# Ordering on the Vector engine in the pre-added weight sums of the last layer's seven-product feed-forward

A Trainium2 kernel in raw Bass, reviewed for correctness before it was run.

## The reference

~~~python
import math
import jax
import jax.numpy as jnp
from jax import lax
import numpy as np
D_MODEL = 1024
BATCH = 1
SEQ = 512
DEPTH = 2
N_HEADS = 8
Q_LORA = 256
KV_LORA = 128
QK_NOPE = 64
QK_ROPE = 32
QK_DIM = QK_NOPE + QK_ROPE
V_DIM = 64
ATTN_WIDTH = N_HEADS * V_DIM
ROPE_THETA = 10000.0
Q_BLOCK = 128
D_SSM = 512
GROUP_CH = 16
N_GROUPS = D_SSM // GROUP_CH
STATE = 64
DT_MIN = 0.001
DT_MAX = 0.1
D_FF = ((8 * D_MODEL + 3 * 256 - 1) // (3 * 256)) * 256
IN_COLS = Q_LORA + KV_LORA + QK_ROPE + D_SSM + 2 * D_MODEL
EPS = 1e-6
kernel_name = "mla_s5_gated_hybrid_encoder"
def _rmsnorm(x, g):
    xf = x.astype(jnp.float32)
    y = xf * lax.rsqrt(jnp.mean(xf * xf, axis=-1, keepdims=True) + EPS)
    return (y * g.astype(jnp.float32)).astype(x.dtype)
def _rope(x, cos, sin):
    half = x.shape[-1] // 2
    x1, x2 = x[..., :half], x[..., half:]
    c = cos[None, :, None, :].astype(x.dtype)
    s = sin[None, :, None, :].astype(x.dtype)
    return jnp.concatenate([x1 * c - x2 * s, x2 * c + x1 * s], axis=-1)
def _mla(cq, ckv, k_rope, cos, sin, q_lat_g, w_uq, kv_lat_g, w_uk, w_uv, q_norm_g, k_norm_g):
    bsz, seq, _ = cq.shape
    cq = _rmsnorm(cq, q_lat_g)
    ckv = _rmsnorm(ckv, kv_lat_g)
    q = (cq @ w_uq).reshape(bsz, seq, N_HEADS, QK_DIM)
    k_nope = (ckv @ w_uk).reshape(bsz, seq, N_HEADS, QK_NOPE)
    v = (ckv @ w_uv).reshape(bsz, seq, N_HEADS, V_DIM)
    k_r = jnp.broadcast_to(k_rope[:, :, None, :], (bsz, seq, N_HEADS, QK_ROPE))
    k = jnp.concatenate([k_nope, k_r], axis=-1)
    q = _rmsnorm(q, q_norm_g)
    k = _rmsnorm(k, k_norm_g)
    q = jnp.concatenate([q[..., :QK_NOPE], _rope(q[..., QK_NOPE:], cos, sin)], axis=-1)
    k = jnp.concatenate([k[..., :QK_NOPE], _rope(k[..., QK_NOPE:], cos, sin)], axis=-1)
    scale = 1.0 / math.sqrt(QK_DIM)
    n_blk = seq // Q_BLOCK
    qb = q.reshape(bsz, n_blk, Q_BLOCK, N_HEADS, QK_DIM).transpose(1, 0, 2, 3, 4)
    def attend(qi):
        s = jnp.einsum('bqhd,bkhd->bhqk', qi, k, preferred_element_type=jnp.float32) * scale
        p = jax.nn.softmax(s, axis=-1)
        return jnp.einsum('bhqk,bkhv->bqhv', p.astype(v.dtype), v)
    o = lax.map(attend, qb)
    return o.transpose(1, 0, 2, 3, 4).reshape(bsz, seq, ATTN_WIDTH)
def _scan_combine(left, right):
    a1, b1 = left
    a2, b2 = right
    return a1 * a2, a2 * b1 + b2
def _s5_bidir(u, lam_re, lam_im, log_dt, b_re, b_im, c_re, c_im, d_skip):
    bsz, seq, _ = u.shape
    uf = u.astype(jnp.float32)
    ug = uf.reshape(bsz, seq, N_GROUPS, GROUP_CH).astype(jnp.complex64)
    y = d_skip.astype(jnp.float32) * uf
    for direction in range(2):
        lam = lax.complex(lam_re[direction].astype(jnp.float32), lam_im[direction].astype(jnp.float32))
        dt = jnp.exp(log_dt[direction].astype(jnp.float32))[:, None]
        lam_bar = jnp.exp(lam * dt)
        bmat = lax.complex(b_re[direction].astype(jnp.float32), b_im[direction].astype(jnp.float32))
        b_bar = ((lam_bar - 1.0) / lam)[..., None] * bmat
        bu = jnp.einsum('bsgc,gpc->bsgp', ug, b_bar)
        a = jnp.broadcast_to(lam_bar[None, None], (1, seq, N_GROUPS, STATE))
        _, states = lax.associative_scan(_scan_combine, (a, bu), reverse=(direction == 1), axis=1)
        cmat = lax.complex(c_re[direction].astype(jnp.float32), c_im[direction].astype(jnp.float32))
        y = y + jnp.real(jnp.einsum('bsgp,gcp->bsgc', states, cmat)).reshape(bsz, seq, D_SSM)
    return y.astype(u.dtype)
def _swiglu(x, w_gate, w_up, w_down):
    return (jax.nn.silu(x @ w_gate) * (x @ w_up)) @ w_down
def setup_inputs(seed: int = 0) -> dict:
    key = jax.random.key(seed)
    ks = jax.random.split(key, 32)
    def nrm(k, shape, fan_in):
        return jax.random.normal(k, shape, jnp.float32) * (fan_in ** -0.5)
    def gain(k, shape):
        return 1.0 + 0.02 * jax.random.normal(k, shape, jnp.float32)
    L = DEPTH
    n_idx = jnp.arange(STATE, dtype=jnp.float32)
    lam_re = -0.5 + 0.01 * jax.random.normal(ks[15], (L, 2, N_GROUPS, STATE), jnp.float32)
    lam_im = math.pi * n_idx + 0.01 * jax.random.normal(ks[16], (L, 2, N_GROUPS, STATE), jnp.float32)
    log_dt = jax.random.uniform(ks[17], (L, 2, N_GROUPS), jnp.float32,
                                minval=math.log(DT_MIN), maxval=math.log(DT_MAX))
    return {
        "x": jax.random.normal(ks[0], (BATCH, SEQ, D_MODEL), jnp.float32),
        "norm1_g": gain(ks[1], (L, D_MODEL)),
        "w_in": nrm(ks[2], (L, D_MODEL, IN_COLS), D_MODEL),
        "q_lat_g": gain(ks[3], (L, Q_LORA)),
        "w_uq": nrm(ks[4], (L, Q_LORA, N_HEADS * QK_DIM), Q_LORA),
        "kv_lat_g": gain(ks[5], (L, KV_LORA)),
        "w_uk": nrm(ks[6], (L, KV_LORA, N_HEADS * QK_NOPE), KV_LORA),
        "w_uv": nrm(ks[7], (L, KV_LORA, N_HEADS * V_DIM), KV_LORA),
        "q_norm_g": gain(ks[8], (L, QK_DIM)),
        "k_norm_g": gain(ks[9], (L, QK_DIM)),
        "w_attn_up": nrm(ks[10], (L, ATTN_WIDTH, D_MODEL), ATTN_WIDTH),
        "ssm_lam_re": lam_re,
        "ssm_lam_im": lam_im,
        "ssm_log_dt": log_dt,
        "ssm_b_re": nrm(ks[11], (L, 2, N_GROUPS, STATE, GROUP_CH), 2 * GROUP_CH),
        "ssm_b_im": nrm(ks[12], (L, 2, N_GROUPS, STATE, GROUP_CH), 2 * GROUP_CH),
        "ssm_c_re": nrm(ks[13], (L, 2, N_GROUPS, GROUP_CH, STATE), 2 * STATE),
        "ssm_c_im": nrm(ks[14], (L, 2, N_GROUPS, GROUP_CH, STATE), 2 * STATE),
        "ssm_d": jax.random.normal(ks[18], (L, D_SSM), jnp.float32),
        "w_glu": nrm(ks[19], (L, D_SSM, 2 * D_MODEL), D_SSM),
        "w_o": nrm(ks[20], (L, D_MODEL, D_MODEL), D_MODEL),
        "norm2_g": gain(ks[21], (L, D_MODEL)),
        "w_ffn_gate": nrm(ks[22], (L, D_MODEL, D_FF), D_MODEL),
        "w_ffn_up": nrm(ks[23], (L, D_MODEL, D_FF), D_MODEL),
        "w_ffn_down": nrm(ks[24], (L, D_FF, D_MODEL), D_FF),
    }
def reference(x, norm1_g, w_in, q_lat_g, w_uq, kv_lat_g, w_uk, w_uv, q_norm_g, k_norm_g,
              w_attn_up, ssm_lam_re, ssm_lam_im, ssm_log_dt, ssm_b_re, ssm_b_im, ssm_c_re,
              ssm_c_im, ssm_d, w_glu, w_o, norm2_g, w_ffn_gate, w_ffn_up, w_ffn_down):
    seq = x.shape[1]
    inv_freq = 1.0 / (ROPE_THETA ** (jnp.arange(0, QK_ROPE, 2, dtype=jnp.float32) / QK_ROPE))
    ang = jnp.arange(seq, dtype=jnp.float32)[:, None] * inv_freq[None, :]
    cos, sin = jnp.cos(ang), jnp.sin(ang)
    o1 = Q_LORA
    o2 = o1 + KV_LORA
    o3 = o2 + QK_ROPE
    o4 = o3 + D_SSM
    o5 = o4 + D_MODEL
    for l in range(DEPTH):
        xn = _rmsnorm(x, norm1_g[l])
        proj = xn @ w_in[l]
        cq, ckv, k_rope = proj[..., :o1], proj[..., o1:o2], proj[..., o2:o3]
        u = proj[..., o3:o4]
        gate_a = jax.nn.sigmoid(proj[..., o4:o5])
        gate_b = jax.nn.sigmoid(proj[..., o5:])
        attn = _mla(cq, ckv, k_rope, cos, sin, q_lat_g[l], w_uq[l], kv_lat_g[l], w_uk[l],
                    w_uv[l], q_norm_g[l], k_norm_g[l])
        branch_a = attn @ w_attn_up[l]
        y = _s5_bidir(u, ssm_lam_re[l], ssm_lam_im[l], ssm_log_dt[l], ssm_b_re[l], ssm_b_im[l],
                      ssm_c_re[l], ssm_c_im[l], ssm_d[l])
        z = jax.nn.gelu(y) @ w_glu[l]
        branch_b = z[..., :D_MODEL] * jax.nn.sigmoid(z[..., D_MODEL:])
        x = x + (gate_a * branch_a + gate_b * branch_b) @ w_o[l]
        x = x + _swiglu(_rmsnorm(x, norm2_g[l]), w_ffn_gate[l], w_ffn_up[l], w_ffn_down[l])
    return x
_drawn_inputs = setup_inputs
def setup_inputs(seed=0):
    import zlib
    import numpy as np
    out = dict(_drawn_inputs(seed))
    spreads = {}
    factors = {'norm1_g': 7.756,
     'q_lat_g': 8.0,
     'kv_lat_g': 8.0,
     'q_norm_g': 8.0,
     'k_norm_g': 8.0,
     'ssm_lam_re': 8.0,
     'ssm_b_re': 3.269,
     'ssm_b_im': 3.287,
     'ssm_c_re': 3.261,
     'ssm_c_im': 3.247,
     'norm2_g': 2.679}
    for name, (base, spread) in spreads.items():
        noise = np.random.default_rng([zlib.crc32(name.encode()), seed]).standard_normal(out[name].shape)
        drawn = base * np.exp(spread * noise) if base else spread * noise
        out[name] = jnp.asarray(drawn.astype(out[name].dtype))
    for name, factor in factors.items():
        out[name] = (out[name] * factor).astype(out[name].dtype)
    return out
~~~

## The kernel before

This version failed with a data race:

~~~text
RaceCondition: Single-core race (core 0)
READ(wsum_146) without proper synchronization with prior op WRITE(wsum_146) which is DVE instruction #1152, but this READ is only synchronized with DVE instructions through #1151.
Prior Instruction I-6063 : DVE TensorTensor out=[dt.float32@wsum_146_set+512:[[2048, 128], [1, 512]]] in=[dt.float32@wsum_146_set:[[2048, 128], [1, 512]], dt.float32@stage_more_147_set+512:[[2048, 128], [1, 512]]] op=AluOpType.add  update:S[s12_ready]++1
Current Instruction I-6072 : DVE TensorTensor out=[dt.float32@wsum_146_set+1024:[[2048, 128], [1, 512]]] in=[dt.float32@wsum_146_set+512:[[2048, 128], [1, 512]], dt.float32@stage_more_147_set:[[2048, 128], [1, 512]]] op=AluOpType.add  update:S[s34_ready]++1
~~~

Parts that the change does not touch are left out, as marked.

~~~python
from contextlib import ExitStack
import numpy as np
import concourse.bass as bass
from concourse import mybir
ALU = mybir.AluOpType
ACT = mybir.ActivationFunctionType
AX = mybir.AxisListType
F32 = mybir.dt.float32
F32R = mybir.dt.float32r
P = 128
D_MODEL, SEQ, DEPTH = 1024, 512, 2
HEADS, QK, NOPE, ROPE, VD = 8, 96, 64, 32, 64
Q_LORA, KV_LORA = 256, 128
D_SSM, GCH, STATE = 512, 16, 64
D_FF = ((8 * D_MODEL + 3 * 256 - 1) // (3 * 256)) * 256
EPS = 1e-6
THETA = 10000.0
KT = D_MODEL // P
TT = SEQ // P
QC, LC = Q_LORA // P, (Q_LORA + KV_LORA) // P
LAT = Q_LORA + KV_LORA + ROPE
HALF = ROPE // 2
PAIRS = HEADS // 2
UNITS = 2 * TT
FB = D_FF // P
CHUNK = P // GCH
NCH = SEQ // CHUNK
BLOCKS = D_SSM // P
BG = P // GCH
PG = BG // 2
C8 = PG * 2
NPW = CHUNK + 1
KW = (2 * CHUNK - 1) * GCH
HC = D_MODEL // 2
S_U, S_LAT, S_GATE, S_ATT, S_UP, S_GLU, S_WO, S_FFN = 0, 4, 8, 24, 28, 32, 40, 48
HALVES = ((0, 11), (11, 11))
S_HALF = (S_FFN, S_FFN + 3 * 11)
S_DOWN = (S_FFN + 2 * 11, S_HALF[1] + 2 * 11)
HB = 11
RAW = S_GATE + 10
PREP_AT = tuple(10 + 5 * b for b in range(BLOCKS))
def down_slot(m, count):
    return min(count - 1, max(0, (count * (m + 2) - 1) // 8 - 2))
SLABS = S_DOWN[1] + 11
LAST = SLABS * (DEPTH - 1) + S_FFN
PARTS = ((0, 4), (4, 4), (8, 3))
QT = 4 * P
HTOK = SEQ // 2
X2, X1, X3, X5, X6, X7, X4 = range(7)
PRODUCTS = {"P2": (0, 0, X2), "P1": (0, 1, X1), "P5": (1, 0, X5), "P6": (1, 1, X6), "P3": (2, 0, X3),
# ... lines 51 to 63 left out
FAST = down_slab(len(PARTS) - 1, KT)
DONE = {}
# ... lines 66 to 73 left out
RING = 4
STAGES = 2
RAWS = 2 * RING
AHEAD = 3
C32 = BLOCKS * C8
PAR = 3 * C32 + 2 * C32 * GCH
DEEP = 3
STEPS = UNITS * PAIRS
UP_ORDER = [(c, k) for c in range(2) for k in range(PAIRS)]
QKV = 2 * (QK + NOPE + VD)
QKC = 2 * (QK + NOPE)
GCOLS = 2 * KT + LC
INT = 2 * C8 * P
CPN = 2 * C8 * NPW * GCH
TRN = 2 * C8 * NCH
CTD = CPN + TRN
SM_SCALE = 1.0 / float(np.sqrt(QK))
MAGIC = 12582912.0
TWO_PI = 2 * np.pi
PI_A, PI_B = 6.28125, 0.00193500518798828125
PI_C = TWO_PI - PI_A - PI_B
PI_IN = 3.1415925
def build(nc, xT, stream, gcols, gqk, grows, dskip, params, cmat, rope, ident_in, out):
    with ExitStack() as ctx:
        def sem(name):
            return ctx.enter_context(nc.semaphore(name))
        def sb(name, shape, dt=F32):
            return ctx.enter_context(nc.sbuf_tensor(name, shape, dt))
        X = sb("X", [P, KT, SEQ])
# ... lines 103 to 117 left out
        SS = sb("SS", [P, SEQ])
        RS = sb("RS", [P, SEQ])
# ... lines 120 to 126 left out
        KD = sb("KD", [P, 2, GCH])
        KR = sb("KR", [P, TT, ROPE])
# ... lines 129 to 132 left out
        ARENA = 109 * 1024
        ctx.enter_context(nc.sbuf_tensor("arena", [P, ARENA // 4 + 8], F32))
# ... lines 135 to 144 left out
        XGB = KT * SEQ * 4 * 2
# ... lines 146 to 149 left out
        BPI = [[nc.alloc_sbuf_tensor_at(f"BPI0{i}", [P, 2, C8, P], F32, offset=gates_at + (KT + 4 * i) * SEQ * 4)
# ... lines 151 to 182 left out
        RV = r.take("RV", [P, 2, C8 * NCH])
        RT = r.take("RT", [P, 2, C8 * NCH])
        r.at += 1024
        S = r.take("S", [P, 2, C8, NCH])
        LZ = r.take("LZ", [P, TT, LAT])
# ... lines 188 to 238 left out
        QW = r.take("QW", [P, TT, 2, QK])
        KW_ = r.take("KW_", [P, TT, 2, QK])
# ... lines 241 to 269 left out
        GX = r.take("GX", [P, 4, SEQ])
        XT = r.take("XT", [P, 2, 4, HTOK])
# ... lines 272 to 276 left out
        XH = nc.alloc_sbuf_tensor_at("XH", [P, 7, 4, HTOK], F32R, offset=gates_at)
# ... lines 278 to 284 left out
        u_scr = nc.dram_tensor("u_scr", [BLOCKS, CHUNK, P, NCH], F32).ap()
        y_scr = nc.dram_tensor("y_scr", [BLOCKS, CHUNK, P, NCH], F32).ap()
        in_scr = nc.dram_tensor("in_scr", [DEPTH, BLOCKS, P, INT], F32).ap()
        ctd_scr = nc.dram_tensor("ctd_scr", [DEPTH, BLOCKS, P, CTD], F32).ap()
        toep_scr = nc.dram_tensor("toep_scr", [DEPTH, BLOCKS, CHUNK, GCH, BG, P], F32).ap()
        ps = ctx.enter_context(nc.psum_tensor("ps", [P, 8, SEQ], F32))
# ... lines 291 to 416 left out
        V_BANK = (4, 2)
        LAT_BANK = ((2, 3, 4), (4, 5, 2))
        def gate_bank(l, g):
            return 4 + g % 2 if l and g in (2, 3) else g % 2
        TURN = ((0, 7), (2, 6), (1, 7), (3, 6))
        TURN_FIRST = ((0, 0), (2, 1), (1, 2), (3, 3))
# ... lines 423 to 1213 left out
        def _(dve):
            tt, ts, stt, cp = dve.tensor_tensor, dve.tensor_scalar, dve.scalar_tensor_tensor, dve.tensor_copy
            MUL, ADD, SUB = ALU.mult, ALU.add, ALU.subtract
# ... lines 1217 to 1346 left out
            def turns(l, ms):
                TR = TRa[l]
# ... lines 1349 to 1361 left out
            def output_powers(l, b, part):
                cols = slice(C8 * b, C8 * b + C8)
                CP = maps_of(CPp[l])
# ... lines 1365 to 1424 left out
            for l in range(0, DEPTH):
# ... lines 1426 to 1482 left out
                def states(b):
                    i = b % 2
                    TR = turns_of(CPTR[i])
# ... lines 1486 to 1572 left out
                    states(0)
                    gate(10)
                    remainder(S_GATE + 12)
                    states(1)
                    gate(11)
                    remainder(S_GATE + 13)
                    remainder(S_GATE + 14)
                    dve.wait_ge(in_stored[1], 32)
                    gate(12)
                    states(2)
                    gate(13)
                    remainder(S_GATE + 15)
                    states(3)
                    gate(14)
                    for c in range(LC):
                        turned_latents(c)
                    gate(15)
                else:
                    states(0)
                    gate(0)
                    latents()
                    gate(1)
                    states(1)
                    for g in (2, 3, 4):
                        gate(g)
                    states(2)
                    gate(5)
                    gate(6)
                    states(3)
                    gate(7)
                    turned_latents(0)
                    turned_latents(1)
                    gate(8)
                    turned_latents(2)
                    for g in range(9, 2 * KT):
                        gate(g)
                def squares(hp):
                    for t in range(TT):
                        i = hp * TT + t
                        o = ps[:, qkv_bank(i), 0:QKC]
                        dve.wait_ge(qkv_copied, PAIRS * TT * l + i + 1)
                        tt(qks[hp % 2][:, t, :], o, qkv[hp][:, t, 0:QKC], MUL).then_inc(qk_sq, 1)
                    dve.drain()
                def sums(hp):
                    q = qks[hp % 2]
                    if hp == 1:
                        dve.wait_ge(qk_sqa, TT * l + TT)
                    dve.tensor_reduce(ast[:, hp, 0, :], q[:, :, 0:2 * QK].rearrange("p t (h q) -> p t h q", h=2),
                                      AX.X, ADD)
                    dve.tensor_reduce(ast[:, hp, 1, :], q[:, :, 2 * QK:QKC].rearrange("p t (h q) -> p t h q", h=2),
                                      AX.X, ADD)
                    dve.drain()
                    k2 = ast[:, hp, 1, :].rearrange("p (t h) -> p t h", h=2)
                    tt(k2, k2, kss[:, :, None].broadcast_to([P, TT, 2]), ADD).then_inc(qk_ss, 1)
                def inverse(first, last):
                    dve.wait_ge(qk_rms, 3 * l + first + 1)
                    dve.reciprocal(ast[:, first:last], ast[:, first:last]).then_inc(qk_inv, 1)
                    dve.drain()
                def normed_keys(hp):
                    inv = ast[:, hp, 1, :].rearrange("p (t h) -> p t h", h=2)
                    tt(KW_[:, :, :, 0:NOPE], qkv[hp][:, :, 2 * QK:QKC].rearrange("p t (h q) -> p t h q", h=2),
                       inv[:, :, :, None].broadcast_to([P, TT, 2, NOPE]), MUL)
                    tt(KW_[:, :, :, NOPE:QK], KR[:, :, None, :].broadcast_to([P, TT, 2, ROPE]),
                       inv[:, :, :, None].broadcast_to([P, TT, 2, ROPE]), MUL).then_inc(k_normed, 1)
                def turned(hp, i):
                    n = PAIRS * l + hp
                    c, bank = (TURN if hp else TURN_FIRST)[i]
                    dve.wait_ge(qkTh_ready, 4 * n + (i + 1))
                    stt(qkTl[hp % 2][:, c, :], ps[0:QK, bank, :], gcol2[:, c // 2:c // 2 + 1],
                        qkTh[hp % 2][:, c, :].bitcast(F32), MUL, SUB).then_inc(qkT_ready, 1)
                def added(hp, h):
                    n = PAIRS * l + hp
                    half = slice(h * VD, (h + 1) * VD)
                    if hp:
                        dve.wait_ge(o_ready, n)
                    dve.wait_ge(o_other, 2 * n + h + 1)
                    tt(of[half, :], ps[half, 4 + h, :], oth[half, :], ADD).then_inc(o_added, 1)
                def scaled(hp):
                    dve.wait_ge(r_copied, PAIRS * l + hp + 1)
                    dve.drain()
                    tt(of[:], of[:], Rn[:], MUL).then_inc(o_scaled, 1)
                def output(hp):
                    dve.wait_ge(oh_ready, PAIRS * l + hp + 1)
                    tt(oTl[:, hp, :], of[:], oTh[:, hp, :].bitcast(F32), SUB).then_inc(o_ready, 1)
                squares(0)
                sums(0)
                inverse(0, 1)
                normed_keys(0)
                squares(2)
                sums(1)
                inverse(1, 2)
                for i in range(4):
                    turned(0, i)
                squares(3)
                for a in range(STEPS + 2):
                    hp, u = a // UNITS, a % UNITS
                    at = STEPS * l + a
                    if a < STEPS:
                        e = a % DEEP
                        dve.wait_ge(score_ps, at + 1)
                        dve.reduce_max(nmx[:, e:e + 1], ps[:, a % 2, :], AX.X, negate=True).then_inc(max_ready, 1)
                    if a >= UNITS and u == 3:
                        added(hp - 1, 0)
                    if a < STEPS and hp + 1 < PAIRS and u >= 4:
                        turned(hp + 1, u - 4)
                    if a in (1, 3):
                        sums(2 + a // 2)
                    if a == 5:
                        inverse(2, PAIRS)
                    if a and u == 0:
                        dve.wait_ge(exp_ready, at)
                        dve.reciprocal(prc[:, (hp - 1) % 2, :], psm[:, (hp - 1) % 2, :]).then_inc(prc_ready, 1)
                    if 2 <= a < STEPS + 2:
                        v = a - 2
                        o = (slice(None), v // 2 % 2, slice(None), slice(v % 2 * P, (v % 2 + 1) * P))
                        dve.wait_ge(pTh_ready, at - 1)
                        tt(pTl[o], ps[:, 2 + v % 2, :].rearrange("p (t q) -> p t q", q=P),
                           pTh[o].bitcast(F32), SUB).then_inc(pT_ready, 1)
                    if a < STEPS and hp and u == 5:
                        added(hp - 1, 1)
                added(PAIRS - 1, 0)
                added(PAIRS - 1, 1)
                scaled(PAIRS - 1)
                output(PAIRS - 1)
                def gelu_split(i):
                    dve.wait_ge(gelu_ready, BLOCKS * l + i + 1)
                    tt(gyl[:, i, :], gel[:, i % 2, :], gyh[:, i, :].bitcast(F32), SUB).then_inc(gy_ready, 1)
                dve.wait_ge(gate_done, 2 * KT * l + 2 * KT)
                for j in range(4):
                    dve.wait_ge(slab_done, RING + SLABS * l + S_UP + j + 1)
                    for c in range(2):
                        m = 2 * j + c
                        tt(gates[:, m, :], gates[:, m, :], ps[:, 2 * (j % 2) + c, :], MUL).then_inc(up_free, 1)
                    if j in (1, 2):
                        gelu_split(2 * j - 2)
                        gelu_split(2 * j - 1)
                for i in range(0, KT // 4):
                    for j in range(4):
                        m = 4 * i + j
                        mx = mix[:, j % 2, :]
                        dve.drain()
                        dve.wait_ge(sig_ready, KT * l + m + 1)
                        tt(mx, ps[:, 4 + 2 * (j % 2), :], sig[:, j % 2, :], MUL).then_inc(glu_free, 1)
                        dve.drain()
                        tt(mx, mx, gates[:, KT + m, :], MUL)
                        dve.drain()
                        tt(mx, mx, gates[:, m, :], ADD)
                        dve.drain()
                        cp(mixh[:, m, :], mx)
                        dve.drain()
                        tt(mixl[:, m, :], mx, mixh[:, m, :].bitcast(F32), SUB).then_inc(mix_ready, 1)
                if l + 1 < DEPTH:
                    dve.memset(SS[:], 0.0)
                    for i in range(0, KT // 4):
                        for j in range(4):
                            m = 4 * i + j
                            dve.wait_ge(slab_done, RING + SLABS * l + S_WO + 1 + m)
                            tt(X[:, m, :], X[:, m, :], ps[:, j, :], ADD).then_inc(xm_ready, 1)
                            dve.drain()
                            dve.wait_ge(x2h_ready, KT * l + m + 1)
                            stt(xg2l[:, m, :], X[:, m, :], gcol[:, bass.ds(GCOLS * l + KT + m, 1)], xg2h[:, m, :].bitcast(F32), MUL, SUB)
                            tt(SS[:], SS[:], sq[:, j % 2, :], ADD).then_inc(x2_ready, 1)
                    dve.wait_ge(rms_ready, 2 * l + 2)
                    dve.reciprocal(RS[:], RS[:]).then_inc(rs_ready, 1)
                    dve.drain()
                    for h, (first, count) in enumerate(HALVES):
                        for k in range(count):
                            b = k % 2
                            at = FB * l + first + k + 1
                            dve.wait_ge(slab_done, RING + SLABS * l + S_HALF[h] + 2 * k + 1)
                            tt(act1[:, b, :], ps[:, 4 + 2 * b, :], RS[:], MUL).then_inc(gn_ready, 1)
                            dve.wait_ge(slab_done, RING + SLABS * l + S_HALF[h] + 2 * k + 2)
                            tt(act2[:], ps[:, 5 + 2 * b, :], RS[:], MUL).then_inc(ffn_free, 1)
                            dve.drain()
                            dve.wait_ge(silu_ready, at)
                            tt(hid[:, b, :], act1[:, b, :], act2[:], MUL).then_inc(hid_ready, 1)
                            dve.drain()
                            dve.wait_ge(hidh_ready, at)
                            tt(hidl[:, k, :], hid[:, b, :], hidh[:, k, :].bitcast(F32), SUB).then_inc(hidl_ready, 1)
                            if l + 1 < DEPTH:
                                prepare(l + 1, (count + KT) * h + k)
                        for m in range(KT):
                            if count * (m + 1) % 8:
                                tiles_done += 1
                                dve.wait_ge(down_done, tiles_done)
                            else:
                                dve.wait_ge(slab_done, RING + SLABS * l + S_DOWN[h] + count * (m + 1) // 8)
                            last = tt(X[:, m, :], X[:, m, :], ps[:, m % 2, :], ADD)
                            last.then_inc(x_ready if h else x_part, 1)
                            if h and l + 1 < DEPTH:
                                normed_x(l + 1, m)
                                summed_x(l + 1, m)
                            if l + 1 < DEPTH:
                                prepare(l + 1, (count + KT) * h + count + m)
            def fast_loaded(z):
                dve.wait_ge(fast_staged[z % 4], 16 * (z // 4 + 1))
            def sums_first(q):
                a, b = fast_stage(pair_slab(q)), fast_stage(pair_slab(q) + 1)
                fast_loaded(pair_slab(q))
                fast_loaded(pair_slab(q) + 1)
                tt(wsum[:, 0, :], b[:, 0:QT], b[:, QT:2 * QT], ADD)
                dve.drain()
                tt(wsum[:, 1, :], wsum[:, 0, :], a[:, QT:2 * QT], ADD).then_inc(s12_ready, 1)
            def sums_last(q):
                a, b = fast_stage(pair_slab(q)), fast_stage(pair_slab(q) + 1)
                tt(wsum[:, 3, :], a[:, QT:2 * QT], b[:, 0:QT], ADD)
                tt(wsum[:, 2, :], wsum[:, 1, :], a[:, 0:QT], ADD).then_inc(s34_ready, 1)
            def low(i, q):
                s = fast_slot(i)
                source = (fast_stage(pair_slab(q)), wsum[:, 0:2, :].rearrange("p i c -> p (i c)"),
                          wsum[:, 2:4, :].rearrange("p i c -> p (i c)"))[i]
                dve.wait_ge(op_hi[i], q + 1)
                tt(wl[:, s, :], source, wh[:, s, :].bitcast(F32), SUB).then_inc(op_lo[i], 1)
            def down_low(h, m):
                s, w = fast_slot(m), 2 * PARTS[h][1] * P
                dve.wait_ge(wh_ready, plain(h, m) + 1 - RAW)
                tt(wl[:, s, 0:w], fast_stage(down_slab(h, m))[:, 0:w], wh[:, s, 0:w].bitcast(F32), SUB).then_inc(wl_ready, 1)
            def normed_t(j):
                dve.wait_ge(xt_hi, j + 1)
                tt(XLr[:, X5 - 1:X4, j, :], XT[:, j % 2], XH[:, X5:X4 + 1, j, :].bitcast(F32), SUB).then_inc(xt_ready, 1)
            l = DEPTH - 1
            dve.memset(SS[:], 0.0)
            for m in range(KT):
                if m == KT - 2:
                    sums_first(0)
                    low(0, 0)
                if m == KT - 1:
                    sums_last(0)
                    low(1, 0)
                dve.wait_ge(slab_done, RING + SLABS * l + S_WO + 1 + m)
                tt(X[:, m, :], X[:, m, :], ps[:, m % 4, :], ADD).then_inc(xm_ready, 1)
                dve.drain()
                if m and m % 2 == 0:
                    normed_t(m // 2 - 1)
                dve.wait_ge(x2h_ready, KT * l + m + 1)
                tt(SS[:], SS[:], sq1[:, m % 2, :], ADD).then_inc(x2_ready, 1)
                if m % 2:
                    j, e, o = m // 2, (m - 1) % 4, m % 4
                    one, two = slice(0, HTOK), slice(HTOK, SEQ)
                    xt = XT[:, j % 2]
                    dve.wait_ge(gx_ready, m + 1)
                    tt(xt[:, X5 - X5, :], GX[:, e, two], GX[:, e, one], SUB)
                    tt(xt[:, X7 - X5, :], GX[:, e, two], GX[:, o, two], SUB)
                    dve.drain()
                    tt(xt[:, X6 - X5, :], GX[:, o, two], xt[:, X5 - X5, :], SUB)
                    dve.drain()
                    tt(xt[:, X4 - X5, :], GX[:, o, one], xt[:, X6 - X5, :], SUB).then_inc(xt_sum, 1)
                    dve.wait_ge(xb_hi, 2 * j + 2)
                    stt(xl_of(X1)[:, j, :], GX[:, e, one], -1.0, XH[:, X1, j, :].bitcast(F32), MUL, SUB)
                    tt(xl_of(X2)[:, j, :], GX[:, o, one], XH[:, X2, j, :].bitcast(F32), SUB)
                    stt(xl_of(X3)[:, j, :], GX[:, o, two], -1.0, XH[:, X3, j, :].bitcast(F32), MUL, SUB).then_inc(xb_ready, 1)
            normed_t(KT // 2 - 1)
            def tile_of(q):
                return (act_, up)[q % 2][:, q // 2 % 2]
            def first_sum(q):
                dve.wait_ge(p_copied, q + 1)
                dve.wait_ge(prod_done, DONE[q, "P2"])
                tt(tile_of(q)[:, 0, 0:HTOK], ps[:, 2 + q % 2, 0:HTOK], part_sums[:, q % 2, 0, :], SUB).then_inc(c11_done, 1)
            def other_sums(q):
                dve.wait_ge(prod_done, DONE[q, "P3"])
                dve.wait_ge(two_copied, q + 1)
                tt(tile_of(q)[:, 0, HTOK:SEQ], part_sums[:, q % 2, 2, :], ps[:, 6 + q % 2, 0:HTOK], SUB)
                dve.wait_ge(prod_done, DONE[q, "P7"])
                dve.wait_ge(five_copied, q + 1)
                tt(tile_of(q)[:, 1, HTOK:SEQ], part_sums[:, q % 2, 1, :], ps[:, 4 + q % 2, 0:HTOK], ADD).then_inc(c22_done, 1)
            def scaled(q):
                i = q // 2
                dve.wait_ge(c21_copied, q + 1)
                dve.drain()
                if q % 2 == 0:
                    tt(act_[:, i % 2], act_[:, i % 2], RS[:, None, :].broadcast_to([P, 2, SEQ]), MUL).then_inc(gn_ready, 1)
                else:
                    dve.wait_ge(silu_ready, FB * l + i + 1)
                    tt(up[:, i % 2], up[:, i % 2], act_[:, i % 2], MUL).then_inc(hid_ready, 1)
            def rest(q):
                i, pair = q // 2, q // 2 - PARTS[part_of(q)][0]
                dve.wait_ge(hidh_ready, FB * l + i + 1)
                tt(hid1l[:, 2 * pair:2 * pair + 2, :], up[:, i % 2], hid1h[:, 2 * pair:2 * pair + 2, :].bitcast(F32), SUB)\
                    .then_inc(hidl_ready, 1)
            for h in range(len(PARTS)):
                first, last = first_of(h), last_of(h)
                for q in range(first, last + 1):
                    if q > first:
                        other_sums(q - 1)
                    low(2, q)
                    if q < last:
                        sums_first(q + 1)
                    first_sum(q)
                    if q == 0:
                        dve.wait_ge(rms_ready, 2 * l + 2)
                        dve.reciprocal(RS[:], RS[:]).then_inc(rs_ready, 1)
                    if q < last:
                        low(0, q + 1)
                        sums_last(q + 1)
                    else:
                        down_low(h, 0)
                    if q > first:
                        scaled(q - 1)
                    if q < last:
                        low(1, q + 1)
                    else:
                        down_low(h, 1)
                    if q > first and q % 2 == 0:
                        rest(q - 1)
                other_sums(last)
                down_low(h, 2)
                scaled(last)
                down_low(h, 3)
                rest(last)
                for m in range(KT):
                    if h + 1 < len(PARTS) and m == RING:
                        sums_first(last + 1)
                    dve.wait_ge(slab_done, RING + plain(h, m) + 1)
                    tt(scaled_down[:, m % 2, :], ps[:, m % 2, :], RS[:], MUL).then_inc(down_read, 1)
                    dve.drain()
                    added = tt(X[:, m, :], X[:, m, :], scaled_down[:, m % 2, :], ADD)
                    if h + 1 == len(PARTS):
                        added.then_inc(x_ready, 1)
                    if m < RING:
                        down_low(h, m + RING)
                    elif h + 1 < len(PARTS):
                        if m == RING:
                            low(0, last + 1)
                            sums_last(last + 1)
                        if m == RING + 1:
                            low(1, last + 1)
            dve.drain()
        @block.tensor
        def _(pe):
            def products(o, wt, x, start, stop, onto=False):
                pe.matmul(o, wt[0], x[0], start=start, stop=False, skip_group_check=onto)
                pe.matmul(o, wt[0], x[1], start=False, stop=False, skip_group_check=onto)
                return pe.matmul(o, wt[1], x[0], start=False, stop=stop, skip_group_check=onto)
            def weight(l, n, a, w):
                s = (SLABS * l + n) % RING
                return wh[:, s, a:a + w], wl[:, s, a:a + w]
            def input_map(l, b, r, bank):
                pe.wait_ge(bpi_ready, BLOCKS * l + b + 1)
                if b or r:
                    pe.wait_ge(inT_ready, 2 * (BLOCKS * l + b) + (r if bank == 2 else 0))
                for c in range(C8):
                    last = pe.transpose(ps[:, bank + c // 4, (c % 4) * P:(c % 4 + 1) * P],
                                        input_map_of(l, b)[:, r, c, :], ident)
                last.then_inc(inT_ps, 1)
            def taps(l, b):
                CP = maps_of(CPp[l])
                pe.wait_ge(cp_ready, BLOCKS * l + b + 1)
                if b:
                    pe.wait_ge(k_ready, BLOCKS * l + b)
                for d in range(2):
                    for r in range(2):
                        for q in range(PG):
                            for gi in range(2):
                                h = slice(gi * STATE, (gi + 1) * STATE)
                                c = 2 * q + d
                                last = pe.matmul(ps[32 * q:32 * q + 32, 2 + gi, d * P:(d + 1) * P],
                                                 BB[l][h, r, C8 * b + c, :],
                                                 CP[h, r, c, d * GCH:d * GCH + P], start=(r == 0), stop=(r == 1))
                last.then_inc(k_ps, 1)
            pe.sem_inc(slab_done, RING)
            def prepare(l, at):
                for b, first in enumerate(PREP_AT):
                    if at == first + 3:
                        if b:
                            pe.wait_ge(k_ready, BLOCKS * l + b)
                        input_map(l, b, 0, 2)
                    if at == first + 4:
                        input_map(l, b, 1, 2)
                    if at == first + 5:
                        pe.wait_ge(inT_ready, 2 * (BLOCKS * l + b) + 2)
                        taps(l, b)
            for l in range(0, DEPTH):
                def ready(n):
                    if l == 0 and n < RAW:
                        pe.wait_ge(raw_ready, n + 1)
                    else:
                        pe.wait_ge(wl_ready, SLABS * l + n + 1 - RAW)
                def projected(o, n, k, start, stop):
                    if l == 0 and n < RAW:
                        return pe.matmul(o, raw_slab(n)[:, k * P:(k + 1) * P], X[:, k, :], start=start, stop=stop)
                    return products(o, weight(l, n, k * P, P), (xgh[:, k, :], xgl[:, k, :]), start, stop)
                for j in range(4):
                    if l or j:
                        ready(S_U + j)
                    else:
                        pe.wait_ge(first_ready, 1)
                    if l and j < 2:
                        pe.wait_ge(x_ready, KT * (l - 1) + KT - 1 + j)
                    for k in range(KT):
                        if l == 0 and j == 0:
                            if k == 2:
                                ready(S_U)
                            pe.wait_ge(x_loaded[k], 16)
                        elif j == 0:
                            pe.wait_ge(xl_ready, KT * l + k + 1)
                        last = projected(ps[:, j, :], S_U + j, k, k == 0, k == KT - 1)
                    last.then_inc(slab_done, 1)
                    if j == 1:
                        pe.wait_ge(xg_ready, KT * l + KT)
                        pe.wait_ge(const_set, 1)
                        pe.matmul(ps[:, 4, :], ones[:], SS[:], start=True, stop=True).then_inc(stat_ready, 1)
                pe.wait_ge(rs_ready, 2 * l + 1)
                pe.wait_ge(const_loaded, 48)
                pe.wait_ge(u_taken, 4 * l + 1)
                for t in range(TT):
                    last = pe.transpose(ps[:, 0, t * P:(t + 1) * P], RS[:, t * P:(t + 1) * P], ident)
                last.then_inc(rcol_ps, 1)
# ... lines 1980 to 2021 left out
                def outputs(b):
                    i = b % 2
                    CP = maps_of(CPTR[i])
# ... lines 2025 to 2387 left out
def lay_out(x, norm1_g, w_in, q_lat_g, w_uq, kv_lat_g, w_uk, w_uv, q_norm_g, k_norm_g,
            w_attn_up, ssm_lam_re, ssm_lam_im, ssm_log_dt, ssm_b_re, ssm_b_im, ssm_c_re,
            ssm_c_im, ssm_d, w_glu, w_o, norm2_g, w_ffn_gate, w_ffn_up, w_ffn_down):
    L = DEPTH
# ... lines 2392 to 2435 left out
    ident = np.concatenate([np.eye(P, dtype=np.float32), np.tile(np.eye(GCH, dtype=np.float32), (BG, 1))], -1)
# ... lines 2437 to 2451 left out
def kernel(**inputs):
# ... lines 2453 to 2457 left out
    for name, a in data.items():
        a = np.ascontiguousarray(a)
        arrays[f"in_{name}"] = a
        args.append(nc.dram_tensor(f"in_{name}", a.shape, mybir.dt.from_np(a.dtype), kind="ExternalInput").ap())
    args.append(nc.dram_tensor("out_x", (KT, P, SEQ), F32, kind="ExternalOutput").ap())
# ... lines 2463 to 2466 left out
~~~

## The change

The last layer's feed-forward uses a seven-product scheme. The Vector engine builds four combinations of two staged weight slabs in `wsum`, and these feed the hi/lo operand splits. `sums_first` and `sums_last` are split so that other Vector work can run between them. The change adds drains so that each sum sees the one it builds on, and so that `wsum` is not rewritten for the next tile while the previous tile's `low` calls still read it.

~~~diff
--- before.py
+++ after.py
@@ -1769,14 +1769,16 @@
             def sums_first(q):
                 a, b = fast_stage(pair_slab(q)), fast_stage(pair_slab(q) + 1)
                 fast_loaded(pair_slab(q))
                 fast_loaded(pair_slab(q) + 1)
+                dve.drain()
                 tt(wsum[:, 0, :], b[:, 0:QT], b[:, QT:2 * QT], ADD)
                 dve.drain()
                 tt(wsum[:, 1, :], wsum[:, 0, :], a[:, QT:2 * QT], ADD).then_inc(s12_ready, 1)
             def sums_last(q):
                 a, b = fast_stage(pair_slab(q)), fast_stage(pair_slab(q) + 1)
                 tt(wsum[:, 3, :], a[:, QT:2 * QT], b[:, 0:QT], ADD)
+                dve.drain()
                 tt(wsum[:, 2, :], wsum[:, 1, :], a[:, 0:QT], ADD).then_inc(s34_ready, 1)
             def low(i, q):
                 s = fast_slot(i)
                 source = (fast_stage(pair_slab(q)), wsum[:, 0:2, :].rearrange("p i c -> p (i c)"),
~~~

## The check

The check is the build for the chip, then a run in the instruction-level simulator with its race detector on. The run must end, and the outputs must be finite and agree with the reference within bounds. The ways it can end:

A. it passes
B. a data race: two accesses to the same memory (SBUF, PSUM or DRAM) that nothing orders, a PSUM bank conflict among them
C. a semaphore race: a wait that different increments can meet, or an increment or clear that is not ordered with a wait and can change what the wait sees
D. deadlock or hang: instructions wait on each other for ever, whether the build finds the cycle, the simulator stops, or the run times out
E. NaN or inf turns up in an output or on the way
F. wrong values: finite, but they differ from the reference by more than the check allows
G. a read of memory that was never written or still holds another tile's data, or an access out of bounds
H. the build refuses the kernel: no space, an operand or instruction that the hardware rules do not allow, or a check of the builder such as low-precision accumulation
I. the chip stops the program with an error

## The review, before the run

**Reported race.** The prior write is `wsum[:, 1, :]` in `sums_first`; the read is in `tt(wsum[:, 2, :], wsum[:, 1, :], a[:, 0:QT], ADD)`. The stage operand is `stage_more` at offset 0, which fits the third of four stage slots. That points to q+1 = 1, inside trip q = 0. Between the two instructions DVE runs `first_sum(0)`, the `RS` reciprocal and `low(0, 1)`. Their waits do not depend on `s12_ready`, so nothing covered the write. The new drain stands directly before the read, after the independent `wsum[:, 3]` sum. The Trainium skill's page "VectorE: DVE Perf Modes" says program order alone does not make a same-engine read-after-write safe, so a drain is the right kind of fix. The call at `m == KT - 1` already had the drain after the X add.

**wsum, slot by slot, in steady trip q.** The order is `other_sums(q-1)`, `low(2,q)`, `sums_first(q+1)`, `first_sum(q)`, `low(0,q+1)`, `sums_last(q+1)`, `scaled(q-1)`, `low(1,q+1)`, `rest`.
- Slot 0 was last read by `low(1,q)` in the previous trip, possibly with no drain after it. The new drain at the top of `sums_first` closes this.
- Slot 1 is written after a second drain. Its old readers, `sums_last(q)` and `low(1,q)`, are behind both drains.
- Slots 2 and 3 were last read by `low(2,q)`, which is ahead of `sums_first(q+1)` and its drains.
- `low(1,q+1)` reads slots 0 and 1 after the new drain in `sums_last`.
- `low(2,q+1)` reads slots 2 and 3. On the first trip of a part `scaled` is skipped, so no drain separates it from `sums_last`. It depends on `op_hi[2]`, whose producer must have passed `s34_ready`. That increment is on the slot 2 write, and slot 3 is drained before it. The same chain already ran for q = 0.
- The other engine's reads of `wsum` end before `op_hi[1]` and `op_hi[2]` are raised, and `low` waits for both before any rewrite.

**Part ends.** `sums_first(last + 1)` runs at `m == RING`. By then all eight `down_low` calls are issued and several drains have passed. The drain after `scaled_down` separates it from `sums_last`. `low(1, last + 1)` comes one trip later.

**Counts.** The change adds no wait and no increment. `s12_ready` and `s34_ready` still rise once per q. `fast_loaded` still waits for 16·(z//4+1) per stage slot. A drain waits only for earlier DVE work, so it cannot close a cycle with another engine.

**Other DVE hazards in the fast path.**
- `first_sum` and `other_sums` into `scaled`: the drain inside `scaled`.
- `act_` and `up` return after four tiles, behind `scaled` drains, `silu_ready` and `hidh_ready`.
- `RS` is inverted in trip 0 and first used in `scaled(0)` after a drain.
- `scaled_down[:, m % 2]`: written, drained, read; its reuse two trips later is behind another drain.
- `XT`: the X5 to X6 to X4 chain is drained at each step; `normed_t` waits on `xt_hi`.
- `SS`: the memset and every accumulation have the X-add drain between them.
- `hid1l` is rewritten in the next part only after DVE has waited on `slab_done` for all eight down tiles.

**Numerics, shapes, space.** No operand, slice or dtype changes. The four sums are the same expressions as before, and nothing is allocated.

**Least trust.** The earlier run stopped in the first trip of the product loop. Tiles 1 to 21, stage refills from slab 4 onward, PSUM bank reuse and the three down phases have not been shown to run under the detector. The Activation, DMA and tensor code for them is not shown. A second race there is the main risk, but every visible dependence closes.

Chances: A 0.71, B 0.15, C 0.02, D 0.04, E 0.01, F 0.05, G 0.01, H 0.005, I 0.005.

Forecast: A

## The result

The version passed the check. It also gave the right result on a Trainium2 chip.

## Why

**The pair that failed before.** The earlier run names a write of slot 1 of `wsum` (offset 512, with `QT` = 512) that raises `s12_ready`. It also names a read of slot 1 by the add into slot 2, which raises `s34_ready`. Those are the last lines of `sums_first` and `sums_last`.

The instruction numbers fix the trip. Eight numbers lie between I-6063 and I-6072. Trip q = 0 has exactly eight instructions there, counting one per wait:
- two waits and the subtract of `first_sum(0)`;
- the `rms_ready` wait and `dve.reciprocal(RS[:], RS[:])`;
- the wait and the subtract of `low(0, 1)`;
- the add into slot 3.

Any other trip of that loop lacks the `rms_ready` pair and has six, and the two call sites outside the loop have a drain in between and a different count. So the pair belongs to `sums_first(1)` and `sums_last(1)`.

The report says the read is synchronized "through #1151", one short of the write. That fits the older drain inside `sums_first`, which stands directly before the slot 1 add. None of the waits in between covered #1152. The new `dve.drain()` in `sums_last` stands after that write and before `tt(wsum[:, 2, :], wsum[:, 1, :], a[:, 0:QT], ADD)`, and this version passes. The same line orders the pair in every later trip.

The slip that would have kept the race is small. A drain placed after the slot 2 add, or only the one at the top of `sums_first`, leaves nothing new between write and read (not run).

**Calls that were already ordered.** `sums_first(0)` runs at `m == KT - 2`. The drain after that trip's X add precedes `sums_last(0)`. At a part's end, `sums_first(last + 1)` runs before the `scaled_down` multiply of `m == RING`. The drain after that multiply precedes `sums_last(last + 1)`.

**Rewriting slots 0 and 1.** `low(1, q)` reads both slots, and `sums_first(q+1)` rewrites them. The new drain at its top covers slot 0, and the older drain covers slot 1. The wait `dve.wait_ge(op_hi[i], q + 1)` in `low` holds this engine until the high part of that operand has been reported. Which reads stand behind that report is in lines left out.

**Rewriting slots 2 and 3.** Their Vector reader, `low(2, q)`, is issued before `sums_first(q + 1)`. Two drains therefore lie between it and `sums_last(q + 1)`.

**Reading slots 2 and 3.** In trip 0 `scaled` is skipped, so no drain separates `sums_last(1)` from `low(2, 1)` in trip 1. The new drain covers the slot 3 write. The slot 2 write rests on `s34_ready` and the `op_hi[2]` chain, whose producer is left out. The passing run shows that the detector accepts it.

**Counts.** No wait or increment was added. A drain waits only for earlier work on its own engine, so it adds no dependence on another engine.

**Not settled.** No run has only one of the two drains, so whether the one in `sums_first` was needed is open. The earlier version is not shown on a chip. The Trainium skill's page "VectorE: DVE Perf Modes" says one intervening Vector operation removed the stale reads it measured, and here several intervene. The detector's report is thus proof of missing ordering, not of wrong values on silicon.

## On a chip

A simulator pass shows that the accesses are ordered by its own rules; how late a Vector write becomes visible on silicon is a matter of timing that it does not measure. The Trainium skill's page "VectorE: DVE Perf Modes" reports stale same-engine reads on trn2 between consecutive instructions. This version also gave the right result on a Trainium2 chip, which shows right values in that run but not that either drain was needed for them.

## The review in hindsight

The forecast was right. The deciding step was "The new drain stands directly before the read, after the independent `wsum[:, 3]` sum", together with the search for other calls of the pair and for each slot's next writer.

The trip was placed by the stage buffer's offset, which only "fits" because `fast_stage` is left out. The instruction numbers in the report give firmer support: eight instructions between write and read occur only when the `RS` reciprocal is among them, in trip q = 0.

One step has a real flaw. For `low(2,q+1)` without a drain, the review leaned on "The same chain already ran for q = 0." That run did not test the semaphore alone. At `m == KT - 1`, `sums_last(0)` is followed by the X add and its `dve.drain()`, so `low(2, 0)` was covered by a drain. The first case without one is `low(2, 1)`, which the earlier run never reached. The conclusion held, but this support for it did not.

## What to carry to other kernels

When two steps of a chain on one engine are split so that other work runs between them, look for a drain or a covering wait on every path from the write to the read; intervening instructions and unrelated waits did not satisfy the detector here. Check each call site separately, since two of the three places that call this pair already had a drain from neighbouring code. Before citing an earlier trip as proof that a semaphore chain works, check that the trip did not also contain a drain. Counting instruction numbers in a race report can fix the loop trip.
